# A change to a kernel

A Trainium2 kernel in raw Bass. Each change is traced through the code before it is run; then its result is given, and at the end why.

## The inputs

From the reference program:

~~~python
D_MODEL = 1024
BATCH = 1
SEQ = 512
DEPTH = 2
HEAD_DIM = 64
BLOCK = 128
LRU_WIDTH = D_MODEL // 2
LRU_BLOCKS = 8
LRU_BLOCK = LRU_WIDTH // LRU_BLOCKS
CONV_WIDTH = 4
LRU_C = 8.0
FOX_HEADS = (D_MODEL // 2) // HEAD_DIM
DIL_HEADS = (D_MODEL // 2) // HEAD_DIM
DIL_PATTERN = ((128, 1), (512, 4), (2048, 16))
SWA_Q_HEADS = (D_MODEL // 2) // HEAD_DIM
SWA_KV_HEADS = 2
SWA_WINDOW = 128
MEM_LEN = 256
XA_HEADS = 4
XA_HEAD_DIM = D_MODEL // XA_HEADS
D_FF = 4 * D_MODEL
ROPE_THETA = 10000.0
EPS = 1e-6
N_EVEN = (DEPTH + 1) // 2
N_ODD = DEPTH // 2
FOX_W = FOX_HEADS * HEAD_DIM
DIL_W = DIL_HEADS * HEAD_DIM
SWA_QW = SWA_Q_HEADS * HEAD_DIM
SWA_KW = SWA_KV_HEADS * HEAD_DIM
AB_IN = 2 * LRU_WIDTH + 3 * FOX_W + FOX_HEADS
AB_MIX = LRU_WIDTH + FOX_W
CD_IN = 3 * DIL_W + SWA_QW + 2 * SWA_KW
CD_MIX = DIL_W + SWA_QW
N_A_LAYERS = (DEPTH + 1) // 2
N_B_LAYERS = DEPTH - N_A_LAYERS
GDN_HEADS = 8
GDN_HEAD_DIM = 128
GDN_WIDTH = GDN_HEADS * GDN_HEAD_DIM
GDN_CONV = 4
def setup_inputs(seed=0):
    out = dict(first_inputs(seed))
    for name, value in second_inputs(seed + 1).items():
        if name != "x":
            out[name + "_2"] = value
    return out
def setup_inputs(seed=0):
    import zlib
    import numpy as np
    out = dict(_drawn_inputs(seed))
    spreads = {}
    factors = {'lru_b_a': 6.303,
     'lru_b_i': 4.944,
     'cd_norm': 2.838,
     'cd_sink': 8.0,
     'xa_norm': 5.18,
     'xa_mem_norm': 3.857,
     'gdn_norm_w_2': 8.0,
     'cmp_k_pos_2': 8.0,
     'cmp_k_w1_2': 3.69,
     'cmp_k_w2_2': 3.899,
     'cmp_v_pos_2': 6.273,
     'ln_mix_g_2': 3.076,
     'ln_mix_b_2': 3.234,
     'ln_ffn_g_2': 3.741,
     'ln_ffn_b_2': 3.547,
     'moe_b_grp_2': 8.0,
     'moe_b_rt_2': 8.0}
    for name, (base, spread) in spreads.items():
        noise = np.random.default_rng([zlib.crc32(name.encode()), seed]).standard_normal(out[name].shape)
        drawn = base * np.exp(spread * noise) if base else spread * noise
        out[name] = jnp.asarray(drawn.astype(out[name].dtype))
    for name, factor in factors.items():
        out[name] = (out[name] * factor).astype(out[name].dtype)
    return out
~~~

## The kernel

This version passes the check below. Parts that the changes do not touch are left out, as marked.

~~~python
import math
from contextlib import ExitStack
import numpy as np
import concourse.bass as bass
from concourse import mybir
F32 = mybir.dt.float32
F32R = mybir.dt.float32r
ACT = mybir.ActivationFunctionType
ALU = mybir.AluOpType
AX = mybir.AxisListType
P = 128
D = 1024
KC = D // P
T = 512
TT = T // P
# ... lines 16 to 18 left out
DH = 64
# ... lines 20 to 46 left out
class Core:
    def __init__(self, nc, ctx, io):
# ... lines 49 to 53 left out
        self.ident = sb("ident", [P, P])
        self.mask = sb("mask", [P, P])
        self.ones = sb("ones", [P, P])
        self.one = sb("one", [P, P])
        self.cols = sb("cols", [P, NCOLS])
        self.small = sb("small", [P, 16])
        self.more = sb("more", [P, 1184])
        self.bank = [ctx.enter_context(nc.psum_tensor(f"bank{i}", [P, 512], F32)) for i in range(8)]
# ... lines 62 to 68 left out
        self.before, self.now = [], []
# ... lines 70 to 80 left out
    def open_top(self):
# ... lines 82 to 84 left out
        self.work = self.lend(self.top_stack, "work", [P, 10240])
# ... lines 86 to 94 left out
    def col(self, name, c=0):
        return self.cols[:, COLS[name][0] + c:COLS[name][0] + c + 1]
    def stage(self, *names):
        bank = self.pools[self.stage_no % 2]
        assert len(names) <= len(bank), len(names)
        self.before, self.now = self.now, bank[:len(names)]
        self.stage_no += 1
        return self.now if len(names) > 1 else self.now[0]
# ... lines 103 to 126 left out
def setup(K):
    nc, io = K.nc, K.io
    loaded, made = K.stage("constants_loaded", "constants_made")
    with nc.Block() as block:
        @block.sync
        def _(sp):
            loads = [(K.cols[:], io["cols"]), (K.ident[:], io["ident"]), (K.mask[:], io["mask"]), (K.h[:], io["x"])]
# ... lines 134 to 139 left out
        def _(pool):
            K.clear_signals_of_the_stage_before(pool)
            pool.memset(K.ones[:], 1.0 / D).then_inc(made, 1)
            pool.memset(K.one[:], 1.0).then_inc(made, 1)
def rms_norm(K, src, gain, dst, width=T):
    nc = K.nc
    squared, summed, eps_in, rooted, inverse, scaled = K.stage(
        "squared", "summed", "eps_added", "rooted", "inverse_ready", "scaled")
    sq = K.work[:, 0:4 * T].rearrange("p (c t) -> p c t", c=4)
    var, std, inv = (K.work[:, (4 + i) * T:(4 + i) * T + width] for i in range(3))
    with nc.Block() as block:
# ... lines 151 to 157 left out
        def _(act):
            for c in range(KC):
                if c >= 4:
                    act.wait_ge(summed, c - 3)
                act.activation(sq[:, c % 4, :width], src[:, c, :], ACT.Square).then_inc(squared, 1)
            act.wait_ge(eps_in, 1)
            act.activation(std, var, ACT.Sqrt).then_inc(rooted, 1)
        @block.tensor
        def _(pe):
            for c in range(KC):
                pe.wait_ge(squared, c + 1)
                pe.matmul(K.bank[0][:, :width], K.ones[:], sq[:, c % 4, :width],
                          start=(c == 0), stop=(c == KC - 1)).then_inc(summed, 1)
        @block.vector
        def _(dve):
            dve.wait_ge(summed, KC)
            dve.tensor_scalar(var, K.bank[0][:, :width], EPS, None, ALU.add).then_inc(eps_in, 1)
            dve.wait_ge(rooted, 1)
            dve.reciprocal(inv, std).then_inc(inverse, 1)
            dve.wait_ge(inverse, 1)
            for c in range(KC):
                dve.scalar_tensor_tensor(dst[:, c, :], src[:, c, :], K.col(gain, c), inv,
                                         ALU.mult, ALU.mult).then_inc(scaled, 1)
def layer_norm(K, gain, bias, dst):
    nc = K.nc
    squared, summed, centred, eps_in, rooted, inverse, scaled, moved = K.stage(
        "squared", "summed", "centred", "eps_added", "rooted", "inverse_ready", "scaled", "moved")
    sq = K.work[:, 0:4 * T].rearrange("p (c t) -> p c t", c=4)
    var, std, inv = (K.work[:, (4 + i) * T:(5 + i) * T] for i in range(3))
    with nc.Block() as block:
# ... lines 188 to 191 left out
        def _(pe):
            for c in range(KC):
                mm = pe.matmul(K.bank[0][:], K.ones[:], K.h[:, c, :], start=(c == 0), stop=(c == KC - 1))
            mm.then_inc(summed, 1)
            for c in range(KC):
                pe.wait_ge(squared, c + 1)
                pe.matmul(K.bank[1][:], K.ones[:], sq[:, c % 4, :], start=(c == 0),
                          stop=(c == KC - 1)).then_inc(summed, 1)
        @block.scalar
        def _(act):
            for c in range(KC):
                act.wait_ge(centred, c + 1)
                if c >= 4:
                    act.wait_ge(summed, c - 2)
                act.activation(sq[:, c % 4, :], dst[:, c, :], ACT.Square).then_inc(squared, 1)
            act.wait_ge(eps_in, 1)
            act.activation(std, var, ACT.Sqrt).then_inc(rooted, 1)
            for c in range(KC):
                act.wait_ge(scaled, c + 1)
                act.activation(dst[:, c, :], dst[:, c, :], ACT.Identity, bias=K.col(bias, c)).then_inc(moved, 1)
        @block.vector
        def _(dve):
            dve.wait_ge(summed, 1)
            for c in range(KC):
                dve.tensor_tensor(dst[:, c, :], K.h[:, c, :], K.bank[0][:], ALU.subtract).then_inc(centred, 1)
            dve.wait_ge(summed, 1 + KC)
            dve.tensor_scalar(var, K.bank[1][:], LN_EPS, None, ALU.add).then_inc(eps_in, 1)
            dve.wait_ge(rooted, 1)
            dve.reciprocal(inv, std).then_inc(inverse, 1)
            dve.wait_ge(inverse, 1)
            dve.wait_ge(squared, KC)
            for c in range(KC):
                dve.scalar_tensor_tensor(dst[:, c, :], dst[:, c, :], K.col(gain, c), inv,
                                         ALU.mult, ALU.mult).then_inc(scaled, 1)
class Split:
    def __init__(self, K, hi_ready, done, x_hi_ready, x_ready):
        self.K, self.t0 = K, K.tile
        self.hi_ready, self.done, self.x_hi_ready, self.x_ready = hi_ready, done, x_hi_ready, x_ready
# ... lines 230 to 232 left out
    def tile_hi(self, act, j, i, before):
        K = self.K
        s, turn, p = self.place(j)
        act.wait_ge(K.landed[s], (i + turn) * 16)
        if not isinstance(before, int) or before > 0:
            act.wait_ge(self.done, before)
        act.activation(K.w_hi[:, p, :], K.ring[:, s, :], ACT.Copy).then_inc(self.hi_ready, 1)
    def tile_lo(self, dve, j, i, n):
        K = self.K
# ... lines 242 to 259 left out
        pe.matmul(bank, w[0], hi, start=start, stop=False)
        pe.matmul(bank, w[0], lo, start=False, stop=False)
        return pe.matmul(bank, w[1], hi, start=False, stop=stop)
def linear(K, n_tiles, src, evacuate, x=None, kb=KC, relu2=None, conv=None):
    names = K.stage("tile_hi_ready", "tile_multiplied", "x_hi_ready", "x_ready", "chunk_taken", "squared",
                    "square_hi_ready", "square_ready", "tap_added", "silu_done", "weights_ready")
    S = Split(K, *names[:4])
    taken, squared, sq_hi, sq_ready, tapped, silu_done, weights_ready = names[4:]
    done = S.done
# ... lines 269 to 293 left out
    def pe_tile(pe, j, i, first):
# ... lines 295 to 303 left out
        mm.then_inc(done, 1)
    with K.nc.Block() as block:
# ... lines 306 to 322 left out
        def _(act):
# ... lines 324 to 327 left out
            def after(act, j, i):
                if conv:
                    for c, bank in chunks(j, i):
                        act.wait_ge(taken, c + 1)
                        act.activation(at(conv[2], c), conv[0][:, bank % 4 * T:(bank % 4 + 1) * T], ACT.Silu).then_inc(silu_done, 1)
                if relu2:
                    act.wait_ge(done, i * RING + (j + 1))
# ... lines 335 to 338 left out
                    for c, bank in chunks(j, i):
                        act.wait_ge(squared, c + 1)
# ... lines 341 to 343 left out
        def _(dve):
# ... lines 345 to 348 left out
            def convolve(dve, j, i):
# ... lines 350 to 353 left out
                dve.wait_ge(done, i * RING + (j + 1))
                for back in range(CONV):
                    for o, (c, bank) in enumerate(chunks(j, i)):
# ... lines 357 to 359 left out
                        if back == 0:
                            if not (isinstance(c, int) and c < 4):
                                dve.wait_ge(silu_done, c - 3)
                            dve.tensor_scalar(y, x[:], w, None, ALU.mult).then_inc(tapped, 1)
                        else:
                            dve.wait_ge(tapped, i * (6 * RING) + (6 * j + 2 * back - 1 + o))
                            dve.scalar_tensor_tensor(y[:, back:], x[:, :T - back], w, y[:, back:], ALU.mult, ALU.add
                                                     ).then_inc(tapped if back < CONV - 1 else taken, 1)
            def after(dve, j, i):
# ... lines 369 to 371 left out
                if not relu2:
                    dve.wait_ge(done, i * RING + (j + 1))
# ... lines 374 to 376 left out
                for c, bank in chunks(j, i):
                    dve.wait_ge(taken, c + 1)
                    s = relu2[0][:, bank % 4, :]
                    dve.tensor_tensor(s, s, s, ALU.mult).then_inc(squared, 1)
# ... lines 381 to 390 left out
def linear_plain(K, n_tiles, rhs, evacuate, width):
    taken = K.stage("chunk_evacuated")
# ... lines 393 to 423 left out
def linear_tokens(K, blocks, lhs, out, tiles=TT):
    nc = K.nc
    taken = K.stage("block_evacuated")
# ... lines 427 to 456 left out
def attention(K, items, subs, load, loads, width, score, bias, turns, weigh, out, cols=P,
              initial=BIG, gate=None, sink=None, guard=False, stage_in=None):
    nc = K.nc
    names = ("operands_even", "operands_odd", "score_bank_free", "max_ready", "exp_done",
             "inverse_ready", "probs_ready", "probs_free", "turn_bank_free", "turned_free", "out_taken",
             "staged", "sum_ready", "sink_exp", "score_done",
             "scores_seen")
    (ops0, ops1, score_free, max_ready, exp_done, inv_ready, probs_ready, probs_free, turn_free,
     turned_free, out_taken, staged, sum_ready, sink_exp, score_done, scores_seen) = K.stage(*names)
    ops = [ops0, ops1]
    W = K.work
# ... lines 468 to 475 left out
    with nc.Block() as block:
# ... lines 477 to 491 left out
        def _(pe):
            pe.sem_inc(probs_free, 2)
            pe.sem_inc(turned_free, 2)
            def do_score(r, u):
# ... lines 496 to 500 left out
                for c, (cs, lhs, rhs, st, en) in enumerate(parts):
                    mm = pe.matmul(K.bank[u % 2][:, cs], lhs, rhs, start=st, stop=en)
                mm.then_inc(score_done, 1)
            def do_turn(r, u):
# ... lines 505 to 507 left out
                for (c, w, j, x) in turns(s, i):
                    mm = pe.transpose(K.bank[2 + u % 2][0:w, x * P:(x + 1) * P], pr[u % 2][:, c:c + w], K.ident[:])
# ... lines 510 to 529 left out
        def _(dve):
            dve.sem_inc(score_free, 2)
            dve.sem_inc(out_taken, 2)
            def do_max(r, u):
# ... lines 534 to 549 left out
                dve.tensor_tensor_reduce(sb[u % 2][:, :w], K.bank[u % 2][:, :w], x, 1.0, first, ALU.add, ALU.max,
# ... lines 551 to 554 left out
            def do_normal(r, u):
# ... lines 556 to 560 left out
                if sink or guard:
                    if sink:
                        dve.wait_ge(sink_exp, r * G + (u + 1))
                        dve.tensor_tensor(d, d, se[:, k:k + 1], ALU.add).then_inc(sum_ready, 1)
# ... lines 565 to 567 left out
                dve.reciprocal(rd[:, k:k + 1], d).then_inc(inv_ready, 1)
# ... lines 569 to 621 left out
def causal_pv(s, b, turned, v, bank, start=True, stop=True, tiles=TT):
    return [(bank[:, j * P:T], v(j), turned[:, j, j * P:T], start and j == 0, stop and j == tiles - 1)
            for j in range(tiles)]
def add_to_h(K, scale=1.0):
    def evacuate(eng, f, psum):
        if scale == 1.0:
            return eng.tensor_tensor(at(K.h, f), psum, at(K.h, f), ALU.add)
        return eng.scalar_tensor_tensor(at(K.h, f), at(K.h, f), scale, psum, ALU.mult, ALU.add)
# ... lines 630 to 639 left out
def mlp(K, gain):
    rms_norm(K, K.h, gain, K.n)
    K.top_stack.close()
    K.big_stack.close()
    K.top_stack = ExitStack()
# ... lines 645 to 655 left out
def recurrence(K):
    nc, io = K.nc, K.io
    (loaded, conv, mmd, sg, dv, ac, gated) = K.stage("loaded", "convolved", "products_done", "sigmoids_done",
# ... lines 659 to 664 left out
    lw = K.work[:, 0:1024].rearrange("p (c m) -> p c m", c=8)
    sp1, sp2, sp3 = K.work[:, 1024:1028], K.work[:, 1028:1032], K.work[:, 1032:1036]
# ... lines 667 to 669 left out
    with nc.Block() as block:
# ... lines 671 to 683 left out
        def _(dve):
            for tap in range(CONV - 1, -1, -1):
# ... lines 686 to 688 left out
                for c in range(4):
                    w = K.col("conv_w", tap * 4 + c)
                    if back == 0:
                        dve.tensor_scalar(c_[:, c, :], u[:, c, :], w, K.col("conv_b", c), ALU.mult,
                                          ALU.add).then_inc(conv, 1)
                    else:
                        dve.scalar_tensor_tensor(c_[:, c, back:], u[:, c, :T - back], w, c_[:, c, back:],
                                                 ALU.mult, ALU.add).then_inc(conv, 1)
            lam = K.cols[:, COLS["lam"][0]:COLS["lam"][0] + 4]
# ... lines 698 to 700 left out
            dve.tensor_tensor(sp3, sp1, sp2, ALU.add).then_inc(dv, 1)
# ... lines 702 to 704 left out
            dve.tensor_scalar(flat(x_), flat(t_), 1.0, None, ALU.add).then_inc(dv, 1)
            dve.wait_ge(dv, 4)
            dve.reciprocal(flat(y), flat(x_)).then_inc(dv, 1)
            dve.tensor_scalar(flat(a_), flat(t_), -1.0, 1.0, ALU.mult, ALU.add).then_inc(dv, 1)
# ... lines 709 to 712 left out
            dve.scalar_tensor_tensor(flat(x_), flat(a_), 1.0, flat(t_), ALU.add, ALU.mult).then_inc(dv, 1)
# ... lines 714 to 718 left out
            for c in range(4):
                dve.tensor_tensor_scan(y[:, c, :], a_[:, c, :], x_[:, c, :], 0.0, ALU.mult, ALU.add).then_inc(dv, 1)
# ... lines 721 to 724 left out
        def _(act):
            lam = K.cols[:, COLS["lam"][0]:COLS["lam"][0] + 4]
# ... lines 727 to 741 left out
            act.activation(flat(t_), flat(x_), ACT.Sqrt).then_inc(ac, 1)
            act.activation(flat(gate), flat(gate), ACT.Gelu_apprx_tanh).then_inc(ac, 1)
def forget_gates(K):
    nc, io = K.nc, K.io
    loaded, mmd, dv, ac, stored = K.stage("loaded", "products_done", "vector_step", "scalar_step", "stored")
    w = K.work[:, 0:64].rearrange("p (k m) -> p k m", k=KC)
    bf = K.work[0:8, 64:65]
    x, y, z, c, ones = (K.work[0:8, 512 * i:512 * (i + 1)] for i in range(1, 6))
    with nc.Block() as block:
# ... lines 751 to 767 left out
        def _(dve):
            dve.memset(ones, 1.0).then_inc(dv, 1)
            dve.wait_ge(mmd, 1)
            dve.tensor_scalar(x, K.bank[0][0:8, :], bf, None, ALU.add).then_inc(dv, 1)
# ... lines 772 to 777 left out
            dve.tensor_tensor_scan(c, ones, x, 0.0, ALU.mult, ALU.add).then_inc(dv, 1)
# ... lines 779 to 786 left out
def pair_attention(K, q, k, v, y, y0, kdiv, bias_kind, strip=None, window=TT, sink=None):
    io = K.io
    W = K.work
# ... lines 790 to 812 left out
    def score(s, i, b):
        r = slice(64 * s, 64 * s + 64)
        w = width(s, i)
        parts = [(slice(0, w), qs[b][r, i * P:(i + 1) * P], ks[b][r, lo(i) * P:(i + 1) * P], True, not fox)]
        if fox:
            parts.append((slice(w - P, w), K.ident[:], K.mask[:], False, True))
# ... lines 819 to 827 left out
    def weigh(s, b, turned, ):
        r = slice(64 * s, 64 * s + 64)
# ... lines 830 to 839 left out
    attention(K, 4, 2, (places, start), 5 if fox else 3, width, score, bias, turns, weigh, out, sink=sink[0] if sink else None,
              stage_in=sink[1] if sink else None)
def cross_attention(K, layer):
# ... lines 843 to 845 left out
    project(K, 4, K.n, copy_to(q, scales=[1 / 16, 1 / 16]))
# ... lines 847 to 849 left out
    got = K.stage("memory_loaded")
# ... lines 851 to 864 left out
    W = K.work
# ... lines 866 to 877 left out
    def score(s, i, b):
        return [(slice(0, MEM), qs[b][:, c, i * P:(i + 1) * P], ks[b][:, c, :], c == 0, c == 1) for c in range(2)]
# ... lines 880 to 885 left out
    attention(K, 4, 1, (places, start), 3, lambda s, i: MEM, score, lambda s, i, b: None,
              lambda s, i: [(0, P, 0, 0), (P, P, 1, 1)], weigh, out)
    project(K, 4, y, add_to_h(K))
def mixer0(K):
    rms_norm(K, K.h, "ab_norm", K.n)
    project(K, 4, K.n, copy_to(K.b[0]))
    recurrence(K)
    project(K, 4, K.n, copy_to(K.b[1], scales=[DH ** -0.5, 1.0]))
    v = K.b[2][:, 0:4, :]
    linear_tokens(K, 2, lambda k, i: K.n[:, k, i * P:(i + 1) * P],
                  lambda n, i: v[:, 2 * i:2 * i + 2, n * 256:(n + 1) * 256])
    forget_gates(K)
    pair_attention(K, K.b[1][:, 0:4, :], K.b[1][:, 4:8, :], v, K.b[3], 4, 1, "forget")
    project(K, 4, K.b[3], add_to_h(K))
def rope(K, bufs):
    nc, io = K.nc, K.io
    loaded, turned, kept, part, done = K.stage("tables_loaded", "turned", "times_cos", "times_sin", "rotated")
    cos, sin = K.work[:, 0:T], K.work[:, T:2 * T]
    swap = K.work[:, 2 * T:2 * T + P]
    tmp = [K.work[:, 2048 + i * T:2048 + (i + 1) * T] for i in range(2)]
    xs = [b[:, c, :] for b in bufs for c in range(b.shape[1])]
    with nc.Block() as block:
        @block.sync
        def _(sp):
            for dst, src in ((cos, "cos"), (sin, "sin"), (swap, "swap")):
                sp.dma_start(dst, io[src]).then_inc(loaded, 16)
        @block.tensor
        def _(pe):
            pe.wait_ge(loaded, 48)
            for c, x in enumerate(xs):
                if c >= 8:
                    pe.wait_ge(part, c - 7)
                pe.matmul(K.bank[c % 8][:], swap, x, start=True, stop=True).then_inc(turned, 1)
        @block.gpsimd
        def _(pool):
            K.clear_signals_of_the_stage_before(pool)
            pool.wait_ge(loaded, 48)
            for c, x in enumerate(xs):
                pool.wait_ge(turned, c + 1)
                pool.tensor_tensor(x, x, cos, ALU.mult).then_inc(kept, 1)
        @block.vector
        def _(dve):
            dve.wait_ge(loaded, 48)
            for c, x in enumerate(xs):
                dve.wait_ge(turned, c + 1)
                if c >= 2:
                    dve.wait_ge(done, c - 1)
                dve.tensor_tensor(tmp[c % 2], K.bank[c % 8][:], sin, ALU.mult).then_inc(part, 1)
                dve.wait_ge(kept, c + 1)
                dve.wait_ge(part, c + 1)
                dve.tensor_tensor(x, x, tmp[c % 2], ALU.add).then_inc(done, 1)
def mixer1(K):
    nc, io = K.nc, K.io
    rms_norm(K, K.h, "cd_norm", K.n)
    project(K, 4, K.n, copy_to(K.b[0], scales=[DH ** -0.5, 1.0]))
    vc = K.b[2][:, 0:4, :]
    vd = K.b[2][:, 4:6, :].rearrange("p c (e d) -> p (c e) d", e=2)
    lhs = lambda k, i: K.n[:, k, i * P:(i + 1) * P]
    linear_tokens(K, 2, lhs, lambda n, i: vc[:, 2 * i:2 * i + 2, n * 256:(n + 1) * 256])
    project(K, 3, K.n, copy_to(K.b[1], scales=[DH ** -0.5, 1.0]))
    linear_tokens(K, 1, lhs, lambda n, i: vd[:, 2 * i:2 * i + 2, :])
    rope(K, [K.b[0], K.b[1][:, 0:6, :]])
    dil, swa = K.b[4][:, 0, :], K.b[4][:, 1, 0:2 * P]
    sinks, mine = K.b[4][:, 2, 0:8], K.b[4][:, 2, 8:12]
    loaded = K.stage("strips_loaded")
    with nc.Block() as block:
        @block.gpsimd
        def _(pool):
            K.clear_signals_of_the_stage_before(pool)
        @block.sync
        def _(sp):
            sp.dma_start(dil, io["dilated"]).then_inc(loaded, 16)
            sp.dma_start(swa, io["window"]).then_inc(loaded, 16)
            sp.dma_start(sinks, bass.AP(io["sink"].tensor, 0, [[0, P], [1, 8]])).then_inc(loaded, 16)
            sp.wait_ge(loaded, 48)
    pair_attention(K, K.b[0][:, 0:4, :], K.b[0][:, 4:8, :], vc, K.b[3], 0, 1, "strip", strip=dil)
    def stage_in(dve, n, b, staged):
        dve.tensor_copy(mine[:, 2 * b:2 * b + 2], sinks[:, bass.ds(n * 2, 2)]).then_inc(staged, 1)
    pair_attention(K, K.b[1][:, 0:4, :], K.b[1][:, 4:6, :], vd, K.b[3], 4, 2, "strip", strip=swa, window=2,
                   sink=(lambda s, b: mine[:, 2 * b + s:2 * b + s + 1], stage_in))
# ... lines 966 to 1022 stand in the diff
                                                  "turned")
    w = K.work[:, 0:128].rearrange("p (k m) -> p k m", k=KC)
    par = K.work[0:8, 128:130]
    ea = K.work[0:8, 130:131]
    x, y, z, g, gc, beta, ones = (K.work[0:8, 512 * i:512 * (i + 1)] for i in range(1, 8))
    with nc.Block() as block:
        @block.sync
        def _(sp):
            sp.dma_start(w, io["gdn_ab"]).then_inc(loaded, 16)
            sp.dma_start(par, io["gdn_par"]).then_inc(loaded, 16)
            sp.dma_start(K.masks, io["masks"]).then_inc(loaded, 16)
            sp.wait_ge(loaded, 48)
            sp.wait_ge(dv, 9)
            sp.dma_start(io["scr_rows"][0:8, :], gc).then_inc(stored, 16)
            sp.wait_ge(stored, 16)
        @block.gpsimd
        def _(pool):
            K.clear_signals_of_the_stage_before(pool)
        @block.tensor
        def _(pe):
            pe.wait_ge(loaded, 48)
            for part in range(2):
                for k in range(KC):
                    mm = pe.matmul(K.bank[part][0:8, :], w[:, k, 8 * part:8 * part + 8], K.n[:, k, :],
                                   start=(k == 0), stop=(k == KC - 1))
                mm.then_inc(mmd, 1)
            pe.wait_ge(dv, 9)
            pe.wait_ge(ac, 5)
            for part, rows in enumerate((gc, beta)):
                for ch in range(TT):
                    mm = pe.transpose(K.bank[2][:, (part * TT + ch) * 8:(part * TT + ch) * 8 + 8],
                                      rows[:, ch * P:(ch + 1) * P], K.ident[0:8, 0:8])
            mm.then_inc(turned, 1)
        @block.scalar
        def _(act):
            act.wait_ge(loaded, 48)
            act.activation(ea, par[:, 0:1], ACT.Exp).then_inc(ac, 1)
            act.wait_ge(dv, 2)
            act.activation(z, x, ACT.Abs).then_inc(ac, 1)
            act.wait_ge(ac, 2)
            act.activation(z, z, ACT.Exp, scale=-1.0).then_inc(ac, 1)
            act.wait_ge(ac, 3)
            act.activation(z, z, ACT.Ln, bias=1.0).then_inc(ac, 1)
            act.wait_ge(mmd, 2)
            act.activation(beta, K.bank[1][0:8, :], ACT.Sigmoid).then_inc(ac, 1)
        @block.vector
        def _(dve):
            dve.memset(ones, 1.0).then_inc(dv, 1)
            dve.wait_ge(mmd, 1)
            dve.wait_ge(loaded, 48)
            dve.tensor_scalar(x, K.bank[0][0:8, :], par[:, 1:2], None, ALU.add).then_inc(dv, 1)
            dve.wait_ge(dv, 2)
            dve.tensor_scalar(y, x, 0.0, None, ALU.max).then_inc(dv, 1)
            dve.wait_ge(dv, 3)
            dve.wait_ge(ac, 4)
            dve.tensor_tensor(y, y, z, ALU.add).then_inc(dv, 1)
            dve.wait_ge(dv, 4)
            dve.tensor_scalar(g, y, ea, -1.0, ALU.mult, ALU.mult).then_inc(dv, 1)
            dve.wait_ge(dv, 5)
            for ch in range(TT):
                cs = slice(ch * P, (ch + 1) * P)
                dve.tensor_tensor_scan(gc[:, cs], ones[:, cs], g[:, cs], 0.0, ALU.mult, ALU.add).then_inc(dv, 1)
            dve.wait_ge(turned, 1)
            dve.tensor_copy(K.gb.rearrange("p h s c -> p s c h"),
                            K.bank[2][:, 0:64].rearrange("p (s c h) -> p s c h", s=2, c=TT)).then_inc(dv, 1)
VECTOR_STEPS = ("columns", "negated", "to_last", "strict", "kbe_column", "queries", "last", "lower", "scores",
                "lowerT", "diag", "diagT", "x", "xT", "x1", "x1T", "x2", "x2T", "x3", "x3T",
                "off0", "z0", "zT0", "off1", "z1", "zT1", "off2", "zT2")
SCALAR_STEPS = ("decay", "exp_row", "exp_column", "exp_to_last", "kbe", "k_dec", "vb", "scoresT", "d2", "d2T",
                "d4", "d4T", "d8", "d8T", "y0", "y1", "y2", "u", "w")
TENSOR_STEPS = ("kk", "qk", "k_tokens", "v_tokens", "lowerT", "scoresT", "d2", "d2T", "x1", "x1T", "d4", "d4T",
                "x2", "x2T", "d8", "d8T", "x3", "x3T", "y0", "z0", "zT0", "y1", "z1", "zT1", "y2", "zT2", "u", "w")
def gdn_heads(K):
    nc, io = K.nc, K.io
    ops, vec, sca, ten = K.stage("operands_loaded", "vector_done", "scalar_done", "tensor_done")
    slot = [[K.work[:, (10 * e + i) * T:(10 * e + i + 1) * T] for i in range(10)] for e in range(2)]
    colb = [K.more[:, 1120 + 32 * e:1120 + 32 * e + 32] for e in range(2)]
    NV, NS, NT = 2 * len(VECTOR_STEPS), 2 * len(SCALAR_STEPS), 2 * len(TENSOR_STEPS)
    def V(name, e):
        return 2 * VECTOR_STEPS.index(name) + e + 1
# ... lines 1103 to 1108 left out
    def mask4(i):
        return K.masks[:, i, :].rearrange("p (a s) -> p a s", a=1).broadcast_to([P, TT, P])
# ... lines 1111 to 1113 left out
    with nc.Block() as block:
# ... lines 1115 to 1129 left out
        def _(pe):
            with pe.Fori(0, GH // 2) as r:
                for name in TENSOR_STEPS:
                    for e in range(2):
                        s = slot[e]
                        bank = lambda i: K.bank[4 * e + i]
                        cs = [slice(c * P, (c + 1) * P) for c in range(TT)]
# ... lines 1137 to 1140 left out
                        def turn(b, src):
                            for c in cs:
                                mm = pe.transpose(bank(b)[:, c], s[src][:, c], K.ident[:])
# ... lines 1144 to 1209 left out
        def _(dve):
            with dve.Fori(0, GH // 2) as r:
                for name in VECTOR_STEPS:
                    for e in range(2):
# ... lines 1214 to 1255 left out
                        elif name == "diag":
# ... lines 1257 to 1262 left out
                        elif name in ("x", "xT"):
                            wait_v("diag" + name[1:])
# ... lines 1265 to 1268 left out
                        elif name in ("x1", "x2", "x3"):
                            wait_t(name + "T")
                            last = dve.tensor_tensor(s[X], s[X], K.bank[b4 + 2][:], ALU.add)
                        elif name in ("x1T", "x2T", "x3T"):
                            last = dve.tensor_tensor(s[XT], s[XT], K.bank[b4 + 3][:], ALU.add)
# ... lines 1274 to 1285 left out
        def _(act):
            with act.Fori(0, GH // 2) as r:
                for name in SCALAR_STEPS:
                    for e in range(2):
# ... lines 1290 to 1295 left out
                        cs = [slice(c * P, (c + 1) * P) for c in range(TT)]
# ... lines 1297 to 1338 left out
def gdn_scan(K):
    nc = K.nc
    seen, new, out_done, moved, grown, state_ready = K.stage(
        "state_seen", "new_values", "outputs_ready", "outputs_taken", "growth_ready", "state_ready")
    S = K.work[:, 0:1024].rearrange("p (h d) -> p h d", h=GH)
    vn = K.work[:, 1024:2048].rearrange("p (h d) -> p h d", h=GH)
# ... lines 1345 to 1347 left out
    with nc.Block() as block:
# ... lines 1349 to 1352 left out
        def _(pe):
            for ch in range(TT):
                cs = slice(ch * P, (ch + 1) * P)
# ... lines 1356 to 1362 left out
                for g in range(2):
# ... lines 1364 to 1366 left out
                    for j in range(4):
                        h = 4 * g + j
                        js = slice(j * P, (j + 1) * P)
# ... lines 1370 to 1380 left out
        def _(dve):
            for ch in range(TT):
                cs = slice(ch * P, (ch + 1) * P)
                for g in range(2):
                    hs = slice(4 * g, 4 * g + 4)
# ... lines 1386 to 1390 left out
                if ch < TT - 1:
                    for g in range(2):
                        dve.wait_ge(grown, 2 * ch + g + 1)
                        for j in range(4):
                            h = 4 * g + j
                            js = slice(j * P, (j + 1) * P)
                            if ch == 0:
                                dve.tensor_copy(S[:, h, :], K.bank[4 + g][:, js]).then_inc(state_ready, 1)
                            else:
                                dve.scalar_tensor_tensor(S[:, h, :], S[:, h, :], K.last[:, h, ch:ch + 1],
                                                         K.bank[4 + g][:, js], ALU.mult, ALU.add
                                                         ).then_inc(state_ready, 1)
        @block.scalar
        def _(act):
            for ch in range(TT):
                cs = slice(ch * P, (ch + 1) * P)
# ... lines 1407 to 1409 left out
def gdn(K):
    K.masks = K.more[:, 0:128 * 7].rearrange("p (m s) -> p m s", m=7)
    K.gb = K.more[:, 1024:1088].rearrange("p (h s c) -> p h s c", h=GH, s=2)
    K.last = K.more[:, 1088:1120].rearrange("p (h c) -> p h c", h=GH)
    K.open_parts()
    with ExitStack() as stack:
        scratch = K.lend(stack, "taps", [P, 4 * T])
        weights = K.cols[:, COLS["gdn_conv"][0]:COLS["gdn_conv"][0] + 4 * 3 * KC].rearrange("p (w c) -> p w c", w=CONV)
# ... lines 1418 to 1426 left out
    chunk_norm(K, [K.b[0][:, c, :] for c in range(KC)], 1.0 / P, EPS, lambda c: K.col("gdn_norm"),
               gates=[K.b[3][:, c, :] for c in range(KC)])
    project(K, 4, K.b[0], add_to_h(K))
    layer_norm(K, "mix_g0", "mix_b0", K.n)
def scale_to_h(K, scale):
    moved = K.stage("moved")
# ... lines 1433 to 1439 left out
class Router:
    def __init__(self, K, layer, work, gates, signals):
        self.K, self.layer, self.G = K, layer, gates
        (self.loaded, self.logits_ready, self.vector_step, self.scalar_step, self.turned, self.copied, self.stored,
         self.first_gate_in, self.gates_in) = signals
        W = work
# ... lines 1446 to 1456 left out
        K, io = self.K, self.K.io
# ... lines 1458 to 1473 left out
    def turn(self, pe):
        pe.wait_ge(self.vector_step, 29)
        for i in range(TT):
            mm = pe.transpose(self.K.bank[5][0:EXPERTS, i * P:(i + 1) * P], self.gate[:, i, :], self.K.ident[:])
# ... lines 1478 to 1484 left out
    def choose(self, dve):
        K, dv, ac, par, lg, gate = self.K, self.vector_step, self.scalar_step, self.par, self.lg, self.gate
        gm, ge, gsum, eq, rank, one_g, prod, sel, m1, q1, m2, q2, s2, es, ec, esum, fac = self.choice
        def over(x, n):
            return x.broadcast_to([P, TT, n])
# ... lines 1490 to 1494 left out
        def first_of_the_largest(x, m, n, dst):
            step(dve.tensor_tensor(eq, x, over(m, n), ALU.is_equal))
            step(dve.tensor_tensor(eq, eq, par[:, 20:24].rearrange("p (a m) -> p a m", a=1).broadcast_to([P, TT, 4]),
# ... lines 1498 to 1502 left out
        step(dve.tensor_tensor(lg, K.bank[4][:, 0:80].rearrange("p (i m) -> p i m", i=TT),
                               par[:, 0:20].rearrange("p (a m) -> p a m", a=1).broadcast_to([P, TT, 20]), ALU.add))
# ... lines 1505 to 1509 left out
        step(dve.tensor_reduce(gsum, ge, AX.X, ALU.add))
        g4 = one_g.rearrange("p i (g a) -> p i g a", a=1).broadcast_to([P, TT, 4, 4])
        e4 = lambda x: x.rearrange("p i (g e) -> p i g e", g=4)
        step(dve.tensor_tensor(e4(prod), e4(lg[:, :, 4:20]), g4, ALU.mult))
        step(dve.tensor_reduce(sel, prod.rearrange("p i (g e) -> p i e g", g=4), AX.X, ALU.add))
        step(dve.tensor_reduce(m1, sel, AX.X, ALU.max))
        first_of_the_largest(sel, m1, 4, q1)
        step(dve.scalar_tensor_tensor(s2, q1, NEG, sel, ALU.mult, ALU.add))
# ... lines 1518 to 1521 left out
        step(dve.tensor_tensor(q1, q1, q2, ALU.add))
        step(dve.tensor_tensor(ec, es, q1, ALU.mult))
        step(dve.tensor_reduce(esum, ec, AX.X, ALU.add))
        step(dve.tensor_tensor(esum, esum, gsum, ALU.mult))
        step(dve.reciprocal(fac, esum))
        step(dve.tensor_tensor(ec, ec, over(fac, 4), ALU.mult))
        step(dve.tensor_tensor(e4(gate), g4, ec.rearrange("p i (a e) -> p i a e", a=1).broadcast_to([P, TT, 4, 4]),
# ... lines 1529 to 1532 left out
def experts(K, layer, src):
    (hi_ready, done, x_hi_ready, x_ready, first_half, silu, weighted, mul, hd_hi_ready, hidden, out_ready, added,
     scaled, *routing) = K.stage(
        "tile_hi_ready", "tile_multiplied", "x_hi_ready", "x_ready", "first_half_ready", "silu_done",
        "silu_weighted", "multiplied", "hidden_hi_ready", "hidden_ready", "output_ready", "added", "scaled",
# ... lines 1538 to 1541 left out
    K.top_stack = ExitStack()
    K.open_parts()
    stack = ExitStack()
    G = K.lend(stack, "gates", [P, EXPERTS, T])
    sg, hd = (K.lend(stack, n, [P, 2, T]) for n in ("silu", "hidden"))
    hd_hi, hd_lo = (K.lend(stack, n, [P, 2, T], F32R) for n in ("hidden_hi", "hidden_lo"))
    router = Router(K, layer, K.lend(stack, "router", [P, 1536]), G, routing)
    S = Split(K, hi_ready, done, x_hi_ready, x_ready)
# ... lines 1550 to 1555 left out
    with K.nc.Block() as block:
# ... lines 1557 to 1561 left out
        def _(pool):
            K.clear_signals_of_the_stage_before(pool)
            pool.tensor_scalar(K.h[:], src[:], ALPHA, None, ALU.mult).then_inc(scaled, 1)
        @block.tensor
        def _(pe):
            def expert(r, x, first):
# ... lines 1568 to 1570 left out
                for c in range(2):
                    for m in range(2):
# ... lines 1573 to 1582 left out
                        mm.then_inc(first_half if c == 0 else done, 1)
                j = 3 * x + 2
                S.wait_tile(pe, j, r * 3)
                for half in range(2):
                    for k in range(2):
# ... lines 1588 to 1591 left out
                        for b in range(4):
# ... lines 1593 to 1597 left out
                            if k == 1:
                                mm.then_inc(done if f == 7 else out_ready, 1)
# ... lines 1600 to 1606 left out
        def _(act):
            def expert(r, x, first):
# ... lines 1609 to 1615 left out
                for c in range(2):
                    if c == 0:
                        act.wait_ge(first_half, e * 2 + 1)
                    else:
                        act.wait_ge(done, e * 3 + 1)
                    act.activation(sg[:, c, :], K.bank[2 * c][:], ACT.Silu).then_inc(silu, 1)
                    if c == 1:
                        tile_hi(act, r, 3 * x + 2)
                    act.wait_ge(mul, e * 2 + (c + 1))
# ... lines 1625 to 1631 left out
        def _(dve):
            def add_outputs(e):
                for f in range(KC):
                    if f < 7:
                        dve.wait_ge(out_ready, e * 7 + (f + 1))
                    else:
                        dve.wait_ge(done, e * 3 + 3)
                    dve.tensor_tensor(K.h[:, f, :], K.h[:, f, :], K.bank[4 + f % 4][:], ALU.add).then_inc(added, 1)
            def expert(r, x, first):
# ... lines 1641 to 1649 left out
                if first and x == 0:
# ... lines 1651 to 1653 left out
                    dve.wait_ge(scaled, 1)
                for c in range(2):
# ... lines 1656 to 1658 left out
                    dve.wait_ge(silu, n)
# ... lines 1660 to 1662 left out
                    else:
                        dve.wait_ge(done, e * 3 + 2)
                    dve.wait_ge(weighted, n)
                    dve.tensor_tensor(hd[:, c, :], K.bank[2 * c + 1][:], sg[:, c, :], ALU.mult).then_inc(mul, 1)
# ... lines 1667 to 1682 left out
def compress(K):
    nc, io = K.nc, K.io
    loaded, mmd, copied, silu, second = K.stage("loaded", "first_ready", "positions_copied", "silu_done", "second_ready")
    W = K.work
# ... lines 1687 to 1690 left out
    with nc.Block() as block:
# ... lines 1692 to 1700 left out
        def _(pe):
            pe.wait_ge(loaded, 48)
            for kv in range(2):
                for half in range(2):
                    s, n = (t0 + 2 * kv + half) % RING, (t0 + 2 * kv + half) // RING + 1
                    pe.wait_ge(K.landed[s], 16 * n)
                    for r16 in range(16):
# ... lines 1708 to 1711 left out
                        for b in range(2):
                            rows = slice(64 * b, 64 * b + 64)
# ... lines 1714 to 1717 left out
            pe.wait_ge(silu, 4)
# ... lines 1719 to 1732 left out
        def _(act):
            for kv in range(2):
                act.wait_ge(copied, kv + 1)
                for b in range(2):
                    act.activation(hid[kv].rearrange("p (c b) n -> p b c n", b=2)[:, b],
                                   K.bank[3 * kv + b][:, 0:2 * NCMP].rearrange("p (c n) -> p c n", c=2),
                                   ACT.Silu, bias=pc[:, kv:kv + 1]).then_inc(silu, 1)
    K.take(4)
def bias_rows(K):
    nc, io = K.nc, K.io
    loaded, mmd, copied, stored, sg = K.stage("loaded", "products_done", "copied", "stored", "sigmoids_done")
    W = K.work
# ... lines 1745 to 1747 left out
    with nc.Block() as block:
# ... lines 1749 to 1778 left out
        def _(act):
            act.wait_ge(mmd, 3)
            for i in range(TT):
                act.activation(K.gates[:, :, i, :], K.bank[2][:, i * 48:(i + 1) * 48].rearrange("p (h b) -> p h b", b=3),
                               ACT.Sigmoid).then_inc(sg, 1)
def nsa_attention(K):
    io = K.io
    W, E = K.work, K.b[4].rearrange("p c t -> p (c t)")
# ... lines 1787 to 1818 left out
    def score(s, i, b):
        a, br = kind(s)
        r = slice(64 * a, 64 * a + 64)
        keys = (kss, kws, kcs)[br][b]
        return [(slice(0, width(s, i)), qs[b][r, i * P:(i + 1) * P], keys[r, 0:width(s, i)], True, True)]
# ... lines 1824 to 1834 left out
        bank = K.bank[4 + b][64 * a:64 * a + 64, :]
# ... lines 1836 to 1843 left out
    def stage_in(dve, n, b, staged):
        dve.tensor_copy(gts[b].rearrange("p a i n -> p a (i n)"),
                        K.gates.rearrange("p h i n -> p h (i n)")[:, bass.ds(n * 2, 2), :]).then_inc(staged, 1)
# ... lines 1847 to 1849 left out
def nsa(K):
    K.kc = K.more[:, 0:NG * NCMP].rearrange("p (g n) -> p g n", g=NG)
    K.vc = K.more[0:NCMP, 128:128 + NG * DH].rearrange("p (g n) -> p g n", g=NG)
    K.gates = K.more[:, 384:576].rearrange("p (h i n) -> p h i n", h=NH, i=TT)
# ... lines 1854 to 1860 left out
    project(K, 4, K.n, copy_to(K.b[3], scales=[DH ** -0.5, DH ** -0.5]))
# ... lines 1862 to 1893 left out
def _more_layout(a, g):
    half = np.arange(DH // 2, dtype=np.float32)
    inv = np.float32(10000.0) ** (-half / np.float32(DH // 2))
    ang = np.arange(T, dtype=np.float32)[None, :] * inv.astype(np.float32)[np.arange(P) % 32][:, None]
# ... lines 1898 to 1938 left out
def program(nc, io, out):
    with ExitStack() as ctx:
        K = Core(nc, ctx, io)
        setup(K)
        for name, step in steps(K):
            if name not in globals().get("ONLY", (name,)):
                continue
            done = name
# ... lines 1947 to 1949 left out
        stored = K.stage("output_stored")
        with nc.Block() as block:
# ... lines 1952 to 1955 left out
            def _(sp):
# ... lines 1957 to 1959 left out
                src = K.n if done in NORMED else K.h
# ... lines 1961 to 1975 left out
def _blockdiag(w):
    m = np.zeros((P, 4, P), np.float32)
    for g in range(8):
        r = slice(64 * (g % 2), 64 * (g % 2) + 64)
# ... lines 1980 to 1994 left out
def _layout(inputs):
# ... lines 1996 to 2000 left out
    cols = {"ab_norm": g("ab_norm")[0], "conv_w": g("ab_conv_w")[0], "conv_b": g("ab_conv_b")[0],
            "b_a": g("lru_b_a")[0], "b_i": g("lru_b_i")[0], "lam": g("lru_lambda")[0], "cd_norm": g("cd_norm")[0],
            "final_norm": g("final_norm"), "gdn_conv": g("gdn_conv_w_2")[0], "gdn_norm": g("gdn_norm_w_2")[0]}
    for i in range(2):
        for n, m in [("xa_norm", "xa_norm"), ("mem_norm", "xa_mem_norm"), ("mlp_norm", "mlp_norm"),
                     ("mix_g", "ln_mix_g_2"), ("mix_b", "ln_mix_b_2"), ("ffn_g", "ln_ffn_g_2"), ("ffn_b", "ln_ffn_b_2")]:
            cols[f"{n}{i}"] = g(m)[i]
    a["cols"] = np.concatenate([_cols(cols[n]) for n in COLS], axis=1)
    a["ident"] = np.eye(P, dtype=np.float32)
# ... lines 2010 to 2030 left out
~~~

## The check

Each version is built for the chip and then run in the instruction-level simulator with its race detector on. The run must end, and the outputs must be finite and agree with the reference within bounds. A version can fail by a data race, a semaphore race, a deadlock, NaN or inf, wrong values, a read of memory that it has not written, or a refusal by the build. The simulator fills memory that was never written with NaN and refuses most reads of bytes that still belong to an earlier tile.

## Change 1, to the kernel above

~~~diff
--- before.py
+++ after.py
@@ -966,57 +966,66 @@
     project(K, 4, K.b[3], add_to_h(K))
 def chunk_norm(K, xs, mul, eps, gain, gates=None):
     nc = K.nc
-    squared, summed, eps_in, rooted, inverse, scaled, silu, done = K.stage(
-        "squared", "summed", "eps_added", "rooted", "inverse_ready", "scaled", "silu_done", "done")
-    sq, var, std, inv = ([K.work[:, (4 * j + i) * T:(4 * j + i + 1) * T] for i in range(4)] for j in range(4))
-    n = len(xs)
+    squared, summed, eps_in, rooted, inverse, diagonal, spread, scaled, silu, done = K.stage(
+        "squared", "summed", "eps_added", "rooted", "inverse_ready", "diagonal_ready", "spread", "scaled",
+        "silu_done", "done")
+    sq, diag = ([K.work[:, (4 * j + i) * T:(4 * j + i + 1) * T] for i in range(4)] for j in range(2))
+    n, batch = len(xs), 8
+    var, std, inv = (K.work[:, (8 + i) * T:(8 + i) * T + TT * n] for i in range(3))
+    batches = [slice(b * batch * TT, (b + 1) * batch * TT) for b in range(n // batch)]
+    sums = [K.bank[5 * b][:, 0:batch * TT] for b in range(n // batch)]
     with nc.Block() as block:
         @block.gpsimd
         def _(pool):
             K.clear_signals_of_the_stage_before(pool)
+            for c in range(n):
+                pool.wait_ge(inverse, c // batch + 1)
+                if c >= 4:
+                    pool.wait_ge(spread, c - 3)
+                pool.tensor_tensor(diag[c % 4].rearrange("p (i t) -> p i t", i=TT),
+                                   K.ident[:].rearrange("p (a t) -> p a t", a=1).broadcast_to([P, TT, P]),
+                                   inv[:, c * TT:(c + 1) * TT].rearrange("p (i a) -> p i a", a=1).broadcast_to([P, TT, P]),
+                                   ALU.mult).then_inc(diagonal, 1)
         @block.tensor
         def _(pe):
             for c in range(n):
                 pe.wait_ge(squared, c + 1)
-                if c >= 8:
-                    pe.wait_ge(eps_in, c - 7)
-                pe.matmul(K.bank[c % 8][:], K.one[:], sq[c % 4], start=True, stop=True).then_inc(summed, 1)
+                for i in range(TT):
+                    mm = pe.matmul(sums[c // batch][:, c % batch * TT + i:c % batch * TT + i + 1], sq[c % 4][:, i * P:(i + 1) * P],
+                                   K.one[:, 0:1], start=True, stop=True)
+                mm.then_inc(summed, 1)
+            for c in range(n):
+                pe.wait_ge(diagonal, c + 1)
+                if c >= 4:
+                    pe.wait_ge(scaled, c - 3)
+                pe.matmul(K.bank[1 + c % 4][:], K.one[:], diag[c % 4], start=True, stop=True).then_inc(spread, 1)
         @block.scalar
         def _(act):
+            for c in range(n):
+                if c >= 4:
+                    act.wait_ge(summed, c - 3)
+                act.activation(sq[c % 4], xs[c], ACT.Square).then_inc(squared, 1)
+            for b, cols in enumerate(batches):
+                act.wait_ge(eps_in, b + 1)
+                act.activation(std[:, cols], var[:, cols], ACT.Sqrt).then_inc(rooted, 1)
             if gates:
                 for c in range(n):
                     act.activation(gates[c], gates[c], ACT.Silu).then_inc(silu, 1)
-            for c in range(n + 2):
-                if c < n:
-                    if c >= 4:
-                        act.wait_ge(summed, c - 3)
-                    act.activation(sq[c % 4], xs[c], ACT.Square).then_inc(squared, 1)
-                if c >= 2:
-                    act.wait_ge(eps_in, c - 1)
-                    if c >= 6:
-                        act.wait_ge(inverse, c - 5)
-                    act.activation(std[(c - 2) % 4], var[(c - 2) % 4], ACT.Sqrt).then_inc(rooted, 1)
         @block.vector
         def _(dve):
-            for c in range(n + 2):
-                if c < n:
-                    dve.wait_ge(summed, c + 1)
-                    if c >= 4:
-                        dve.wait_ge(rooted, c - 3)
-                    dve.tensor_scalar(var[c % 4], K.bank[c % 8][:], mul, eps, ALU.mult, ALU.add).then_inc(eps_in, 1)
-                if c >= 2:
-                    k = c - 2
-                    dve.wait_ge(rooted, k + 1)
-                    if k >= 4:
-                        dve.wait_ge(scaled, k - 3)
-                    dve.reciprocal(inv[k % 4], std[k % 4]).then_inc(inverse, 1)
-                    dve.wait_ge(inverse, k + 1)
-                    dve.scalar_tensor_tensor(xs[k], xs[k], gain(k), inv[k % 4], ALU.mult, ALU.mult
-                                             ).then_inc(scaled, 1)
-                    if gates:
-                        dve.wait_ge(scaled, k + 1)
-                        dve.wait_ge(silu, k + 1)
-                        dve.tensor_tensor(xs[k], xs[k], gates[k], ALU.mult).then_inc(done, 1)
+            for b, cols in enumerate(batches):
+                dve.wait_ge(summed, (b + 1) * batch)
+                dve.tensor_scalar(var[:, cols], sums[b], mul, eps, ALU.mult, ALU.add).then_inc(eps_in, 1)
+                dve.wait_ge(rooted, b + 1)
+                dve.reciprocal(inv[:, cols], std[:, cols]).then_inc(inverse, 1)
+            for c in range(n):
+                dve.wait_ge(spread, c + 1)
+                dve.scalar_tensor_tensor(xs[c], xs[c], gain(c), K.bank[1 + c % 4][:], ALU.mult, ALU.mult
+                                         ).then_inc(scaled, 1)
+                if gates:
+                    dve.wait_ge(scaled, c + 1)
+                    dve.wait_ge(silu, c + 1)
+                    dve.tensor_tensor(xs[c], xs[c], gates[c], ALU.mult).then_inc(done, 1)
 def gdn_gates(K):
     nc, io = K.nc, K.io
     loaded, mmd, dv, ac, stored, turned = K.stage("loaded", "products_done", "vector_step", "scalar_step", "stored",
~~~

### Trace

1. One hunk, rewriting `chunk_norm`.
- Semaphores: adds `diagonal` and `spread`, 10 names in all.
- Work buffers: `sq` at columns 0..2047, `diag` at 2048..4095; `var`, `std`, `inv` at 4096, 4608, 5120, each 4n wide.
- PSUM: `sums[b]` is `bank[5*b][:, 0:32]`; the spread products go to banks 1..4.
- GpSimd: a new `tensor_tensor` building `diag`.
- PE: one-column matmuls, then a spread matmul for each chunk.
- ACT: squares, one Sqrt per batch, then Silu.
- DVE: statistics per batch, then scaling from PSUM.

2. Which n? The visible call in `gdn` passes 8 chunks with gates. Lines 1418 to 1426 are left out and may hold another call. The old guard `if c >= 8` suggests that n can exceed 8, so n = 8 and n = 16 are both traced. For n = 8, `batches` is [0:32] and `sums` is bank 0. For n = 16, it adds [32:64] and bank 5. Neither overlaps banks 1..4. `var` for n = 16 covers 4096..4159, below `std` at 4608, and `inv` ends at 5184, inside 10240. The 10 names fit the stage pool, since `attention` takes 16 through the same `assert`.

3. The arithmetic. The matmul computes lhsT.T @ rhs. With lhsT = `sq[c % 4][:, i*P:(i+1)*P]` ([128, 128]) and rhs = `K.one[:, 0:1]`, output partition m holds the sum of squares over features for token 128i+m, in column (c%8)*4+i.
- The global column of `inv` is b*32 + (c%8)*4 + i = 4c+i, which is what `inv[:, c * TT:(c + 1) * TT]` reads. For c = 9: 36..39, in batch 1.
- `diag[p, i, t] = ident[p, t] * inv[p, 4c+i]`.
- The spread gives out[m, 128i+t] = sum over p of diag[p, i, t] = inv[t, 4c+i], the inverse for token 128i+t on every partition.
That equals the old `inv[k % 4]`. `var = sum*mul + eps` is positive, so `inv` is finite and the products with zero stay 0. `K.one` is memset to 1.0 in `setup`, and `K.ident` is loaded there.

4. Do 32 `start=True` matmuls into one bank spoil each other? The Trainium skill, "PSUM — Partial Sum Buffer", states that `first_mm` clears the written-bits of the bank, not the data, and then overwrites its own elements. No matmul here accumulates, so columns 0..31 each keep their value. Every column that DVE reads is written: c%8 in 0..7, i in 0..3.

5. The `sq` ring. ACT at c = 0..3 writes without a wait. At c = 4 it waits `summed >= 1` before overwriting `sq[0]`. `summed` is incremented only on the i = 3 matmul. The Trainium skill, "TensorE: Matmul & The Clock Gate", states that matmuls start and end in program order, which makes one increment on the last matmul sound. At c = 7 the wait is 4, which covers chunk 3. At c = 15 it is 12, which covers chunk 11. PE reads `sq[c % 4]` after `squared >= c + 1`.

6. Bank 0 and bank 5: can DVE read while PE writes? DVE waits `summed >= 8` for bank 0. After chunk 7 PE writes bank 5 (n = 16) or banks 1..4, never bank 0 again. For bank 5 the wait is `summed >= 16`, the last write. The removed `pe.wait_ge(eps_in, c - 7)` guarded bank reuse, and these sum banks are not reused.

7. Statistics chain. `var[:, cols]` is written by DVE, then `eps_in`, and ACT waits b+1. `std[:, cols]` is written by ACT, then `rooted`, and DVE waits b+1. `inv[:, cols]` is written by DVE, then `inverse`, and GpSimd waits `c // batch + 1`: 1 for c = 0..7, 2 for c = 8..15. Batches use disjoint columns, so the removed ring waits on `rooted`, `inverse` and `scaled` have nothing left to guard. DVE writing `inv[:, 32:64]` while GpSimd reads 0..31 touches different bytes.

8. The `diag` ring. GpSimd writes `diag[c % 4]`. At c = 4 it waits `spread >= 1`, the completion of the matmul that read `diag[0]`. At c = 7 it waits 4. PE reads after `diagonal >= c + 1`. No GpSimd instruction reads what the previous one wrote. The rewrite of a slot is ordered after the earlier write through `diagonal`, then `spread`. All operands are in SBUF, start at partition 0, and take partitions from dim 0. The broadcasts are zero steps in later dims, with three dims each.

9. Banks 1..4. Spread c writes bank 1 + c%4. DVE reads it after `spread >= c + 1` and increments `scaled`. At c = 4 PE waits `scaled >= 1` before rewriting bank 1. At c = 7 it waits 4 for bank 4. While DVE reads bank 1 for c = 0, PE may write banks 2..4 only. The output is [128, 512] fp32, one bank. The `scalar_tensor_tensor` has one PSUM tensor input, plus `xs[c]` and the pointer `gain(c)` in SBUF, which respects the one-PSUM-input rule.

10. `xs[c]` is overwritten in place: has Square read it? The chain is `squared` c+1, then the PE sum matmuls, then in PE program order spread c, then `spread >= c + 1`. Also `inverse` follows `summed >= 8`, and `diagonal` follows `inverse`. The read is complete before the write. The gate multiply waits `scaled >= c + 1` for its same-engine read and `silu >= c + 1` for `gates[c]`. Silu touches only `gates`, so moving it after Sqrt creates no new conflict.

11. Deadlock, n = 16. ACT squares c = 0..15 depend only on `summed`, and PE's first loop depends only on `squared`, so all 16 finish. DVE b = 0 issues `var` and waits `rooted >= 1`. ACT, past its squares, waits `eps_in >= 1` and gives it. DVE b = 1 has `summed` = 16 and ACT gives `rooted` = 2. GpSimd then produces `diag` 0..3, PE spreads 0..3, DVE scales 0, and PE proceeds to c = 4 with `diagonal` = 5 after `spread >= 1`. For n = 8 with gates, Silu follows the single Sqrt with no wait, so `silu` reaches 8. No cycle forms.

12. Semaphores. Each has a single incrementing engine: `squared`, `rooted`, `silu` on ACT; `summed`, `spread` on PE; `eps_in`, `inverse`, `scaled`, `done` on DVE; `diagonal` on GpSimd. Each wait value therefore maps to one increment. GpSimd's clear of the previous stage's pool comes first in its stream, ahead of its new waits on this stage's pool. The body of the clear is left out.

13. Legality of the one-column fp32 matmul. The output starts at a 4-byte element in PSUM, N = 1 is under 512, and lhsT and rhs both start at partition 0. A minimum free size for a plain fp32 matmul: the Trainium skill does not say. This remains the open risk for the build, and nothing printed shows a refusal.

14. Weighing. The indices reproduce the old result, every ring reuse has its wait, and no cycle forms. The riskiest new access is the rewrite of banks 1..4 while DVE reads them, closed by `pe.wait_ge(scaled, c - 3)`. Next is the `diag` reuse, closed by `pool.wait_ge(spread, c - 3)`. The remaining doubts are the one-column matmul and the unseen call's chunk count. The version is expected to pass.

Verdict before the run: it passes the check (chance of passing: 80 in 100).

### Result

The version passed the check.

## Why change 1 passed

A near version failed with a data race:

~~~text
PsumBankConflict: PSUM bank conflict (core 0): DVE READ(bank0) and the earlier PE WRITE(bank0) both use PSUM bank 0, partitions 0-31, and nothing orders them: the earlier instruction is PE instruction #6895 and engine DVE is only synchronized with PE instructions through #6886.
Prior Instruction I-13995 :  PE Matmult wait:S[signal0_0]>=11 out=[dt.float32@bank0_set+40:[[512, 128], [1, 1]]] in=[dt.float32@one_set:[[128, 128], [1, 1]], dt.float32@work_90_set+1024:[[10240, 128], [1, 128]]] start_tensor_calc=True stop_tensor_calc=True tile_size=(128, 128) tile_position=(0, 0) 
[cut]
~~~

From that version to this one:

~~~diff
--- before.py
+++ after.py
@@ -974,4 +974,5 @@
     var, std, inv = (K.work[:, (8 + i) * T:(8 + i) * T + TT * n] for i in range(3))
     batches = [slice(b * batch * TT, (b + 1) * batch * TT) for b in range(n // batch)]
+    sums = [K.bank[5 * b][:, 0:batch * TT] for b in range(n // batch)]
     with nc.Block() as block:
         @block.gpsimd
@@ -991,5 +992,5 @@
                 pe.wait_ge(squared, c + 1)
                 for i in range(TT):
-                    mm = pe.matmul(K.bank[0][:, c * TT + i:c * TT + i + 1], sq[c % 4][:, i * P:(i + 1) * P],
+                    mm = pe.matmul(sums[c // batch][:, c % batch * TT + i:c % batch * TT + i + 1], sq[c % 4][:, i * P:(i + 1) * P],
                                    K.one[:, 0:1], start=True, stop=True)
                 mm.then_inc(summed, 1)
@@ -1015,5 +1016,5 @@
             for b, cols in enumerate(batches):
                 dve.wait_ge(summed, (b + 1) * batch)
-                dve.tensor_scalar(var[:, cols], K.bank[0][:, cols], mul, eps, ALU.mult, ALU.add).then_inc(eps_in, 1)
+                dve.tensor_scalar(var[:, cols], sums[b], mul, eps, ALU.mult, ALU.add).then_inc(eps_in, 1)
                 dve.wait_ge(rooted, b + 1)
                 dve.reciprocal(inv[:, cols], std[:, cols]).then_inc(inverse, 1)
~~~

The fragile place is the PSUM bank holding the column sums when `chunk_norm` gets more than one batch. DVE reads batch 0 after `dve.wait_ge(summed, (b + 1) * batch)`, which is 8, while PE runs on into chunks 8 and up with no wait on DVE. The rule is in the Trainium skill, "PSUM — Partial Sum Buffer": two engines on one bank and quadrant collide even at disjoint columns. The checker's message applies the same rule.

The line that keeps it right is `sums = [K.bank[5 * b][:, 0:batch * TT] ...]`: batch 0 goes to bank 0 and batch 1 to bank 5, both clear of the spread banks `1 + c % 4`.

The near version wrote `K.bank[0][:, c * TT + i:c * TT + i + 1]` and read `K.bank[0][:, cols]`. The message's matmul waits for 11 and writes `bank0_set+40`, so c = 10, i = 0 (10 × 4 = 40), reading `sq[2]` at +1024. DVE is synchronized only through #6886, nine instructions before #6895; chunk 7's last matmul lies nine matmuls back (four each for chunks 8 and 9, plus one). The read is therefore batch 0's `tensor_scalar` on columns 0..31, the only DVE read of bank 0 in `chunk_norm` that waits for no more than `summed >= 8`. On a chip that overlap would raise `PSUM_COLLISION` (not run).

The trace in hindsight. Step 6 decided it: it put batch 0 in bank 0 and batch 1 in bank 5, each read after `summed` reaches 8 and 16, with PE never returning to a bank under read. Steps 2, 6 and 11 rested on a guessed n = 16 for a call in left-out lines; the message's c = 10 confirms a call with more than 8 chunks, not its exact count. Step 12 rested on the left-out body of the clear. The result settles the doubt of step 13: the build accepts the one-column fp32 matmul. Step 14 ranked the rewrite of banks 1..4 as riskiest, while the near failure lay in the sum banks.

To carry over. When a change packs many narrow matmul outputs into one PSUM bank and quadrant and another engine reads them batch by batch, check whether PE can still be writing the next batch into that bank and quadrant; disjoint columns do not separate the two engines, so each batch needs its own bank or quadrant, or a wait.
